# A change to a kernel

A Trainium2 kernel in raw Bass. Each change is traced through the code before it is run; then its result is given, and at the end why.

## The inputs

From the reference program:

~~~python
D_MODEL = 1024
BATCH = 1
SEQ = 512
DEPTH = 1
GLA_HEADS = 4
GLA_KEY_DIM = D_MODEL // 2
GLA_VALUE_DIM = D_MODEL
GLA_HEAD_K = GLA_KEY_DIM // GLA_HEADS
GLA_HEAD_V = GLA_VALUE_DIM // GLA_HEADS
GATE_RANK = 16
GATE_NORMALIZER = 16.0
CHUNK = 64
POOL_GROUPS = 4
POOL_WIDTH = D_MODEL // 2
POOL_GROUP_W = POOL_WIDTH // POOL_GROUPS
POOL_OUT_GROUP_W = D_MODEL // POOL_GROUPS
POOL_WINDOWS = (2, 4, 8, 16)
N_BRANCHES = 2
D_FF = -(-8 * D_MODEL // (3 * 256)) * 256
IN_WIDTH = 2 * GLA_KEY_DIM + 2 * GLA_VALUE_DIM + 2 * GATE_RANK + POOL_WIDTH + N_BRANCHES * D_MODEL
EPS = 1e-6
ATTN_HEADS = 8
ATTN_HEAD_DIM = 64
ATTN_WIDTH = ATTN_HEADS * ATTN_HEAD_DIM
DILATED_PATTERNS = ((128, 1), (512, 4), (2048, 16))
ATTN_BLOCK = 128
N_BUCKETS = 32
MAX_DISTANCE = 2048
NEG_INF = -1e30
HGRN_HEADS = 8
HGRN_KEY_DIM = 128
HGRN_VAL_DIM = 128
HGRN_FDIM = HGRN_HEADS * HGRN_KEY_DIM
HGRN_WIDTH = HGRN_HEADS * HGRN_VAL_DIM
HGRN_CHUNK = 64
_drawn_inputs = setup_inputs
def setup_inputs(seed=0):
    out = dict(first_inputs(seed))
    for name, value in second_inputs(seed + 1).items():
        if name != "x":
            out[name + "_2"] = value
    return out
def setup_inputs(seed=0):
    import zlib
    import numpy as np
    out = dict(_drawn_inputs(seed))
    spreads = {}
    factors = {'b_decay_fwd': 5.754,
     'b_decay_bwd': 5.541,
     'gla_norm': 3.584,
     'b_ada_2': 3.353,
     'norm_g_2': 2.896,
     'hgrn_onorm_g_2': 4.064,
     'hgrn_lb_2': 5.58}
    for name, (base, spread) in spreads.items():
        noise = np.random.default_rng([zlib.crc32(name.encode()), seed]).standard_normal(out[name].shape)
        drawn = base * np.exp(spread * noise) if base else spread * noise
        out[name] = __import__('jax').numpy.asarray(drawn.astype(out[name].dtype))
    for name, factor in factors.items():
        out[name] = (out[name] * factor).astype(out[name].dtype)
    return out
~~~

## The kernel

This version passes the check below. Parts that the changes do not touch are left out, as marked.

~~~python
import concourse.bass as bass
from concourse import mybir
from contextlib import ExitStack
import math
import numpy as np
P = 128
DM = 1024
L = 512
KT = DM // P
TT = L // P
GLA_HEADS, DK, DV, CHUNK = 4, 128, 256, 64
NCH = L // CHUNK
# ... lines 13 to 45 left out
HEAD_U = (1, 6, 9, 14, 17)
def value_unit(h):
    return HEAD_U[h // 2 * 2] + 2
def gate_unit(h):
    return HEAD_U[h + 1] - 1
# ... lines 51 to 99 left out
def build(nc, inp, out):
# ... lines 101 to 224 left out
    with ctx:
# ... lines 226 to 268 left out
        s_der = sem("der")
# ... lines 270 to 278 left out
        s_gex = sem("gex")
        s_gfin = sem("gfin")
        s_gmask = sem("gmask")
        s_go = sem("go")
        s_grs = sem("grs")
# ... lines 284 to 287 left out
        s_gt = sem("gt")
# ... lines 289 to 420 left out
        def head_slot(u):
            return (u + 1) % 2
# ... lines 423 to 471 left out
        def _(sp):
# ... lines 473 to 485 left out
            for h in range(GLA_HEADS):
                u = HEAD_U[h]
                load_pair(u, head_slot(u), w_in, C_Q + h * DK, C_K + h * DK)
# ... lines 489 to 492 left out
                load(u + 1, head_slot(u + 1), kview(w_in, C_GA + h * 256, 256))
                if h % 2 == 0:
                    for a in range(2):
                        v = value_unit(h) + a
                        load(v, head_slot(v), kview(w_in[a * L:(a + 1) * L, :], C_V + h * DV, 2 * DV), nk=KT // 2,
                             ncol=2 * DV)
                load(gate_unit(h), head_slot(gate_unit(h)), kview(w_in, C_R + h * DV, 256))
# ... lines 500 to 581 left out
        def _(act):
# ... lines 583 to 644 left out
            def head_evict_qk(h):
                for c, dst, sc in ((0, gq, DK ** -0.5), (1, gk, 1.0)):
                    b, full, _ = TL(HEAD_U[h], c)
# ... lines 648 to 651 left out
            for i in range(8):
                if i == 4:
                    head_evict_qk(0)
                    split_hi(act, 3, 0)
                if i == 7:
                    split_hi(act, 4, 1)
                    for c in range(2):
                        b, full, _ = TL(HEAD_U[0] + 1, c)
                        act.wait_ge(s_acc_full, full)
                        A(cols(sig_ga, c), acc[b][:, :], ACT.Copy).then_inc(s_acc_free[b], 1)
                act.wait_ge(s_up_mm, i + 1)
                if i > 1:
                    act.wait_ge(s_la, 2 * i - 2)
                t = lt[:, i % 2, :]
                A(t, M[i % 4][:, :], ACT.Abs, bias=vcol[:, R_BF + i:R_BF + i + 1]).then_inc(s_la_abs, 1)
                act.wait_ge(s_la_abs, i + 1)
                A(t, t, ACT.Exp, scale=-1.0).then_inc(s_la_exp, 1)
                act.wait_ge(s_la_exp, i + 1)
                A(t, t, ACT.Ln, bias=1.0).then_inc(s_la_ln, 1)
            act.wait_ge(s_bias_row, 2)
            act.dma_start(bias_dram, brow[:, :]).then_inc(s_bias_out, 16)
            act.wait_ge(s_lb, 3)
            A(lbt[:, 3:5, :], lbt[:, 3:5, :], ACT.Exp).then_inc(s_lb, 1)
            A(small[:, 24:32], vcol[:, R_C:R_C + KT], ACT.Sigmoid).then_inc(s_csig, 1)
            def head_evict_ga(h):
                for c in range(2):
                    b, full, _ = TL(HEAD_U[h] + 1, c)
                    act.wait_ge(s_acc_full, full)
                    A(cols(sig_ga, h * 2 + c), acc[b][:, :], ACT.Sigmoid).then_inc(s_acc_free[b], 1)
            def head_evict_v(h):
                for t in range(TT):
                    b, full, _ = TL(value_unit(h), t)
                    act.wait_ge(s_acc_full, full)
                    A(gv[:, :, t, :], acc[b][:, :].rearrange("p (h v) -> p h v", v=DV), ACT.Copy)\
                        .then_inc(s_acc_free[b], 1)
            def head_evict_r(h):
                for c in range(2):
                    b, full, _ = TL(gate_unit(h), c)
                    act.wait_ge(s_acc_full, full)
                    if later(h):
                        act.wait_ge(s_gfin, h * 2 + 1)
                    A(gr[:, c, :], acc[b][:, :], ACT.Sigmoid).then_inc(s_r_sig, 1)
            def derive(h):
                for d in range(2):
                    b = cols(b_all, h + 4 * d)
                    last = b.rearrange("p (n c) -> p n c", c=CHUNK)[:, :, CHUNK - 1 if d == 0 else 0]
                    act.wait_ge(s_b_ready, 8)
                    act.wait_ge(s_consts, 3)
                    if later(h * 6 + 3 * d):
                        act.wait_ge(s_der, h * 6 + 3 * d)
                    A(ex[:, 0, :], b, ACT.Exp, scale=1.0 / 16).then_inc(s_gex, 1)
                    A(ex[:, 1, :], b, ACT.Exp, scale=-1.0 / 16).then_inc(s_gex, 1)
                    A(gfac[:, d, 0, 1 - d::2], last[:, d::2], ACT.Exp, scale=1.0 / 16).then_inc(s_gdec, 1)
                    A(gfac[:, d, 1, d::2], last[:, 1 - d::2], ACT.Exp, scale=1.0 / 16).then_inc(s_gdec, 1)
                    act.wait_ge(s_gdf, h * 2 + d + 1)
                    A(ex[:, 2, :], ex[:, 2, :], ACT.Exp, scale=1.0 / 16).then_inc(s_gex, 1)
            def gla_squares(g):
                for j in range(2):
                    act.wait_ge(s_go, g * 2 + j + 1)
                    A(ex[:, j, :], M[j][:, :], ACT.Square).then_inc(s_gsq, 1)
            def gla_sum_hi(g):
                act.wait_ge(s_gsq_sum, g * 2 + 1)
                A(exh[:, :], ex[:, 0, :], ACT.Copy).then_inc(s_gsq, 1)
            def gla_rs(g):
                nc.scalar.preload_act_table_set(LN_EXP)
                act.wait_ge(s_gsum, g + 1)
                A(ex[:, 2, :], M[2][:, :], ACT.Ln, bias=eps_col[:, :]).then_inc(s_ln, 1)
                act.wait_ge(s_ln, g + 1)
                A(ex[:, 2, :], ex[:, 2, :], ACT.Exp, scale=-0.5).then_inc(s_grs, 1)
            def head_split(u):
                split_hi(act, u, head_slot(u))
            def gate_split(h):
                u = gate_unit(h)
                if h % 2 == 0:
                    act.wait_ge(s_out_half, h // 2 + 1)
                    split_hi(act, u, head_slot(u), lin=0)
                else:
                    head_split(u)
            for c in range(2):
                act.wait_ge(*moved(HEAD_U[0] + 1, c))
                A(cols(sig_ga, c), cols(sig_ga, c), ACT.Sigmoid).then_inc(s_first_gate, 1)
            act.wait_ge(s_bias_out, 16)
# ... lines 734 to 741 stand in the diff
                head_evict_qk(h)
                if h % 2 == 0:
                    head_split(value_unit(h))
                    head_evict_ga(h)
                    head_split(value_unit(h) + 1)
                    gate_split(h)
                    gla_squares(g)
                    gla_sum_hi(g)
                    head_evict_v(h)
                else:
                    gate_split(h)
                    head_evict_ga(h)
                if h % 2:
                    head_split(HEAD_U[h + 1])
                    gla_squares(g)
                    gla_sum_hi(g)
# ... lines 758 to 765 stand in the diff
                for c in range(2):
                    b, full, _ = TL(U_C, 2 * j + c)
                    act.wait_ge(s_acc_full, full)
                    act.wait_ge(s_upad_zero, 1)
                    A(upad[:, 2 * j + c, PAD:PAD + L], acc[b][:, :], ACT.Copy).then_inc(s_acc_free[b], 1)
            for j in range(4):
                if j < 3:
                    split_hi(act, U_C + 3 + j, (3 + j) % 2)
                else:
                    act.wait_ge(s_pw_in, 16)
                    act.wait_ge(s_b_ready, 8)
                    A(pwhi[:, :], pwraw[:, :], ACT.Copy).then_inc(s_unit_hi, 1)
                    split_hi(act, U_BR, 0, lin=first_tile(U_C + 5))
                if j == 0:
                    gla_squares(g)
                if j == 1:
                    gla_rs(g)
                if j == 2:
                    for m in range(NG):
                        act.wait_ge(s_gfin, 2 * GLA_HEADS + 1)
                        act.wait_ge(s_pooled, m + 1)
                        A(phi[:, m, :], upad[:, m, PAD:PAD + L], ACT.Copy).then_inc(s_p_hi, 1)
                    for k in range(KT):
                        A(ohi[:, k, :], o_all[:, k, :], ACT.Copy).then_inc(s_o_hi, 1)
                for c in range(2):
                    b, full, _ = TL(U_C, 4 + 2 * j + c)
                    act.wait_ge(s_acc_full, full)
                    act.wait_ge(s_der, 6 * GLA_HEADS)
                    A(gbm[:, 2 * j + c, :], acc[b][:, :], ACT.Sigmoid).then_inc(s_acc_free[b], 1)
                    if j == 0 and c == 0:
                        gla_sum_hi(g)
            for j in range(4):
                split_hi(act, U_BR + j + 1, (j + 1) % 2, lin=first_tile(U_POOL) if j == 0 else None)
                for c in range(2):
                    k = 2 * j + c
                    act.wait_ge(s_merged, k + 1)
                    A(mhi[:, k, :], sig_ga[:, k, :], ACT.Copy).then_inc(s_merge_hi, 1)
            act.wait_ge(s_merge_lo, KT)
            for j in range(4):
                for k in (2 * j, 2 * j + 1):
                    act.wait_ge(s_x_tr, KT + k + 1)
                    A(xres[:, k, :], M[k % 4][:, :], ACT.Copy).then_inc(s_x_res, 1)
                split_hi(act, U_OUT + j + 1, (U_OUT + j + 1) % 2)
                for k in (2 * j, 2 * j + 1):
                    act.wait_ge(*moved(U_OUT, k))
                    norm_square(0, k)
                    A(hhi[:, k, :], xres[:, k, :], ACT.Copy, scale=vcol[:, R_NF + k:R_NF + k + 1])\
                        .then_inc(s_norm_hi, 1)
            def ffn_split(i, j):
                v = U_FIN + 1 + j
                split_hi(act, v + i * 2, v % 2, lin=first_tile(v - 1) + i * 4)
            def ffn_tile(i, j):
                act.wait_ge(s_f_norm, i * 2 + j + 1)
                A(fsg[:, j, :], fsg[:, j, :], ACT.Sigmoid).then_inc(s_f_sig, 1)
                bu, _, free = TL(U_FIN, 2 * j + 1, 4, i)
                act.wait_ge(s_acc_free[bu], free + 1)
                A(cols(ahi, i * 2 + j), faa[:, j, :], ACT.Copy).then_inc(s_f_hi, 1)
            ffn_split(0, 0)
            norm_rs(0)
            ffn_split(0, 1)
            ffn_tile(0, 0)
            ffn_tile(0, 1)
            with act.Fori(1, FT // 2) as i:
                for j in range(2):
                    ffn_split(i, j)
                    ffn_tile(i, j)
            def ffn_out_split(i, j):
                v = U_FOUT + 1 + j
                split_hi(act, v + i * 4, v % 2, FT // 2 * P if j < 3 else 16 * P, lin=first_tile(v - 1) + i * 4)
            def ffn_out_squares(k):
                act.wait_ge(s_f_x, 2 * k + 2)
                act.wait_ge(s_norm_acc, k + nth(1))
                A(fsg[:, 0, :], cols(xres, k), ACT.Square).then_inc(s_norm_sq, 1)
                act.wait_ge(s_mid_acc, k + 1)
                A(fsg[:, 1, :], cols(xres, k), ACT.Square, scale=col(vcol, k + R_NFIN)).then_inc(s_mid_sq, 1)
            def ffn_out(i):
                for j in range(1, 4):
                    ffn_out_split(i, j)
                    if j == 2:
                        ffn_out_squares(i * 2)
# ... lines 846 to 1106 left out
        def _(dve):
# ... lines 1108 to 1110 left out
            def dve_low(u, slot, n=16 * P):
                dve.wait_ge(s_unit_lo, u)
                dve.wait_ge(s_unit_hi, u + 1)
                V.tensor_tensor(wlo[:, slot, 0:n], raw[:, slot, 0:n], whi[:, slot, 0:n].bitcast(f32), ALU.subtract)\
                    .then_inc(s_unit_lo, 1)
            for n, started in enumerate((s_gfin, s_a_out, s_apv, s_h_out, s_h_rs, s_unit_hi, s_unit_lo)):
# ... lines 1117 to 1151 left out
            def x_square(t):
                dve.wait_ge(s_x_in[t], 16)
                V.tensor_tensor_reduce(out=nht[:, :, :].rearrange("p a n -> p (a n)"), in0=xnat[:, t, :],
                                       in1=xnat[:, t, :], scale=1.0, scalar=0.0, op0=ALU.mult, op1=ALU.add,
                                       accum_out=xss[:, t:t + 1]).then_inc(s_x_sq, 1)
            def x_normalise(t):
                dve.wait_ge(s_x_rms, x_rms_done(t))
                V.tensor_scalar(xnat[:, t, :], xnat[:, t, :], xrs[:, t:t + 1], None, ALU.mult).then_inc(s_x_n, 1)
            x_square(1)
            x_normalise(0)
            x_normalise(1)
            dve.wait_ge(s_x_sq, 1)
            x_square(3)
            x_normalise(2)
            x_normalise(3)
            dve.wait_ge(s_cols, 1)
            for k in range(KT):
                dve.wait_ge(s_norm_hi, k + 1)
                V.scalar_tensor_tensor(hlo[:, k, :], x_bank(k)[:, :], vcol[:, R_NM + k:R_NM + k + 1],
                                       hhi[:, k, :].bitcast(f32), ALU.mult, ALU.subtract).then_inc(s_norm_lo, 1)
            dve.wait_ge(s_lr3, 2)
            V.tensor_tensor(lr3[LR:2 * LR, :], M[0][LR:2 * LR, :], lr3[LR:2 * LR, :].bitcast(f32), ALU.subtract)\
                .then_inc(s_lr3, 1)
            dve.wait_ge(s_cols, 2)
            for i in range(8):
                dve.wait_ge(s_la_abs, i + 1)
                m = M[i % 4]
                V.tensor_scalar(m[:, :], m[:, :], vcol[:, R_BF + i:R_BF + i + 1], 0.0, ALU.add, ALU.min)\
                    .then_inc(s_la, 1)
                dve.wait_ge(s_la_ln, i + 1)
                dve.wait_ge(s_la, 2 * i + 1)
                V.tensor_tensor(m[:, :], m[:, :], lt[:, i % 2, :], ALU.subtract).then_inc(s_la, 1)
                dve.wait_ge(s_la, 2 * i + 2)
                dve.wait_ge(s_rst, 2)
                o, a = (b_all[:, i, :], m[:, :]) if i < 4 else (b_all[:, i, ::-1], m[:, ::-1])
                V.tensor_tensor_scan(o, rst[:, :], a, 0.0, ALU.mult, ALU.add).then_inc(s_b_ready, 1)
            dve.wait_ge(s_cols, 2)
            lb0, lb1 = vcol[:, R_LB0:R_LB0 + 8], vcol[:, R_LB1:R_LB1 + 8]
            V.tensor_tensor(lbt[:, 2, :], lb0, lb1, ALU.max).then_inc(s_lb, 1)
            dve.wait_ge(s_lb, 1)
            V.tensor_tensor(lbt[:, 3, :], lb0, lbt[:, 2, :], ALU.subtract).then_inc(s_lb, 1)
            V.tensor_tensor(lbt[:, 4, :], lb1, lbt[:, 2, :], ALU.subtract).then_inc(s_lb, 1)
            dve.wait_ge(s_csig, 1)
            V.tensor_tensor(silu_c, vcol[:, R_C:R_C + KT], small[:, 24:32], ALU.mult).then_inc(s_silu_c, 1)
            dve.wait_ge(s_lb, 4)
            V.tensor_tensor(lbt[:, 5, :], lbt[:, 3, :], lbt[:, 4, :], ALU.add).then_inc(s_lb, 1)
            dve.wait_ge(s_lb, 5)
            V.reciprocal(lbt[:, 5, :], lbt[:, 5, :]).then_inc(s_lb, 1)
            dve.wait_ge(s_lb, 6)
            V.tensor_tensor(lbt[:, 0, :], lbt[:, 3, :], lbt[:, 5, :], ALU.mult).then_inc(s_lb, 1)
            dve.wait_ge(s_lb, 7)
            V.tensor_scalar(lbt[:, 1, :], lbt[:, 0, :], -1.0, 1.0, ALU.mult, ALU.add).then_inc(s_lb, 1)
            V.tensor_scalar(lbt[:, 2, :], lbt[:, 0, :], 1.0, -1.0, ALU.mult, ALU.add).then_inc(s_lb, 1)
            def gla_derive(h):
                dve.wait_ge(*moved(HEAD_U[h], 0))
                dve.wait_ge(*moved(HEAD_U[h], 1))
                dve.wait_ge(s_b_ready, 8)
                for d in range(2):
                    b = cols(b_all, h + 4 * d).rearrange("p (n c) -> p n c", c=CHUNK)
                    e = CHUNK - 1 if d == 0 else 0
                    last = b[:, :, e:e + 1].to_broadcast([P, NCH, CHUNK])
                    if later(h * 6 + 3 * d):
                        dve.wait_ge(s_der, h * 6 + 3 * d)
                    V.tensor_tensor(ex[:, 2, :].rearrange("p (n c) -> p n c", c=CHUNK), last, b, ALU.subtract)\
                        .then_inc(s_gdf, 1)
                    dve.wait_ge(s_gex, h * 6 + 3 * d + 1)
                    V.tensor_tensor(qe[:, d, :], gq[:, :], ex[:, 0, :], ALU.mult).then_inc(s_der, 1)
                    dve.wait_ge(s_gex, h * 6 + 3 * d + 2)
                    V.tensor_tensor(ke[:, d, :], gk[:, :], ex[:, 1, :], ALU.mult).then_inc(s_der, 1)
                    dve.wait_ge(s_gex, h * 6 + 3 * d + 3)
                    V.tensor_tensor(kd[:, d, :], gk[:, :], ex[:, 2, :], ALU.mult).then_inc(s_der, 1)
                for d in range(2):
                    dve.wait_ge(s_gdec, h * 4 + 2 * d + 2)
                    for out, src, c, done, n0 in ((qi, qe, 0, h * 6 + 3 * d + 1, 2 - 2 * d),
                                                  (kf, kd, 1, h * 6 + 3 * d + 3, 2 * d)):
                        dve.wait_ge(s_der, done)
                        n1 = n0 + NCH - 2
                        V.tensor_tensor(out[:, d, :].rearrange("p (n c) -> p n c", c=CHUNK)[:, n0:n1, :],
                                        src[:, d, :].rearrange("p (n c) -> p n c", c=CHUNK)[:, n0:n1, :],
                                        gfac[:, d, c, n0:n1].rearrange("p (n o) -> p n o", o=1)
# ... lines 1232 to 1239 stand in the diff
                for i in range(P // B):
                    for j in range(P // B):
                        src = [kf[i * B:(i + 1) * B, d, :].rearrange("p (t c) -> p t c", c=P)
                               [:, d:TT - 1 + d, j * B:(j + 1) * B] for d in range(2)]
                        dst = [kdT[j * B:(j + 1) * B, d, d:TT - 1 + d, i * B:(i + 1) * B] for d in range(2)]
                        V.transpose(dst[0], src[0])
                        last = V.transpose(dst[1], src[1])
                last.then_inc(s_kdT, 1)
            def head_r(h):
                for c in range(2):
                    b, _, _ = TL(gate_unit(h), c)
                    dve.wait_ge(s_r_sig, h * 2 + c + 1)
                    V.tensor_tensor(gr[:, c, :], gr[:, c, :], acc[b][:, :], ALU.mult).then_inc(s_acc_free[b], 1)
            def gla_mask(g):
                V.memset(ga_sc[:, :, :], 0.0).then_inc(s_gmask, 1)
                for d in range(2):
                    dve.wait_ge(s_gsc, g * 2 + d + 1)
                    dve.wait_ge(s_gmask, g * 3 + d + 1)
                    dve.wait_ge(s_masks, 1)
                    hold()
                    m = masks[:, d:d + 1, :].to_broadcast([P, TT, P])
                    V.copy_predicated(ga_sc[:, :, :], m, M[2 + d][:, :].rearrange("p (t c) -> p t c", c=P))\
                        .then_inc(s_gmask, 1)
            def gla_states(g):
                for n in range(TT - 1):
                    for d in range(2):
                        kv = state_bank(d, n)
                        dve.wait_ge(s_kv, g * 3 + (d + 1 if n < 2 else 3))
                        if n == 0:
                            V.tensor_copy(st[:, d, 0, :], kv).then_inc(s_gst, 1)
                        else:
                            t = n if d == 0 else TT - 1 - n
                            dve.wait_ge(s_gst, g * 6 + 2 * n + d - 1)
                            dve.wait_ge(s_gfac, g * 6 + 3 * d + 3)
                            V.scalar_tensor_tensor(st[:, d, n, :], st[:, d, n - 1, :], bdec[:, d, t:t + 1], kv,
                                                   ALU.mult, ALU.add).then_inc(s_gst, 1)
            def gla_square_sum(g):
                dve.wait_ge(s_gsq, g * 3 + 2)
                V.tensor_tensor(ex[:, 0, :], ex[:, 0, :], ex[:, 1, :], ALU.add).then_inc(s_gsq_sum, 1)
            def gla_sum_low(g):
                dve.wait_ge(s_gsq, g * 3 + 3)
                V.tensor_tensor(exl[:, :], ex[:, 0, :], exh[:, :].bitcast(f32), ALU.subtract).then_inc(s_gsq_sum, 1)
            def gla_final(g):
                dve.wait_ge(s_grs, g + 1)
                for j in range(2):
                    V.scalar_tensor_tensor(ex[:, j, :], M[j][:, :], col(vcol, g * 2 + (R_GN + j)), ex[:, 2, :],
                                           ALU.mult, ALU.mult).then_inc(s_gt, 1)
                for j in range(2):
                    b, _, free = TL(gate_unit(g), j)
                    dve.wait_ge(s_gt, g * 2 + j + 1)
                    dve.wait_ge(s_acc_free[b], free + 1)
# ... lines 1291 to 1306 stand in the diff
            n_adds = 0
            for m, w in enumerate(POOL_WINDOWS):
                if m == NG - 1:
                    gla_square_sum(g)
                dve.wait_ge(*moved(U_C, m))
                if m > 0:
                    dve.wait_ge(s_pool_mid, m)
                if m > 0:
                    dve.wait_ge(s_pool_side, m)
                if m > 0:
                    dve.wait_ge(s_pooled, m)
                src, n, step, flip = upad[:, m, :], L + 2 * PAD, 1, 0
                while step < w:
                    n -= step
                    dst = (ptmp, ptmp2)[flip][:, 0:n]
                    V.tensor_tensor(dst, src[:, 0:n], src[:, step:step + n], ALU.add).then_inc(s_pool_add, 1)
                    n_adds += 1
                    if m == NG - 1 and step == 1:
                        gla_sum_low(g)
                    dve.wait_ge(s_pool_add, n_adds)
                    src, flip, step = dst, 1 - flip, step * 2
                sums = src[:, PAD - w // 2:PAD - w // 2 + L]
                edges = (ptmp, ptmp2)[flip]
                dve.wait_ge(s_edge_in, 16)
                for side, c0 in ((0, 0), (1, L - PAD)):
                    V.tensor_tensor(edges[:, side * PAD:(side + 1) * PAD], sums[:, c0:c0 + PAD],
                                    edge[:, m, side * PAD:(side + 1) * PAD], ALU.mult).then_inc(s_pool_edge, 1)
                u = upad[:, m, PAD:PAD + L]
                V.scalar_tensor_tensor(u[:, PAD:L - PAD], sums[:, PAD:L - PAD], 1.0 / w, u[:, PAD:L - PAD],
                                       ALU.mult, ALU.subtract).then_inc(s_pool_mid, 1)
                dve.wait_ge(s_pool_edge, 2 * m + 2)
                for side, c0 in ((0, 0), (1, L - PAD)):
                    V.tensor_tensor(u[:, c0:c0 + PAD], edges[:, side * PAD:(side + 1) * PAD], u[:, c0:c0 + PAD],
                                    ALU.subtract).then_inc(s_pool_side if side == 0 else s_pooled, 1)
            gla_final(g)
            dve.wait_ge(s_gfin, 2 * GLA_HEADS + 1)
            for g in range(NG):
                dve.wait_ge(s_p_hi, g + 1)
                dve.wait_ge(s_pool_mid, g + 1)
                dve.wait_ge(s_pool_side, g + 1)
                dve.wait_ge(s_pooled, g + 1)
                V.tensor_tensor(plo[:, g, :], upad[:, g, PAD:PAD + L], phi[:, g, :].bitcast(f32), ALU.subtract)\
                    .then_inc(s_p_lo, 1)
            for k in range(KT):
                dve.wait_ge(s_o_hi, k + 1)
                V.tensor_tensor(olo[:, k, :], o_all[:, k, :], ohi[:, k, :].bitcast(f32), ALU.subtract)\
                    .then_inc(s_o_lo, 1)
            for k in range(KT):
                b, full, free = TL(U_POOL, k)
                dve.wait_ge(s_acc_full, full)
                dve.wait_ge(*moved(U_C, 4 + k))
                V.scalar_tensor_tensor(gbm[:, k, :], acc[b][:, :], vcol[:, R_PS + k:R_PS + k + 1], gbm[:, k, :],
                                       ALU.mult, ALU.mult).then_inc(s_acc_free[b], 1)
            for k in range(KT):
                b, full, free = TL(U_BR, k)
                dve.wait_ge(s_acc_full, full)
                V.tensor_tensor(sig_ga[:, k, :], sig_ga[:, k, :], acc[b][:, :], ALU.mult)\
                    .then_inc(s_acc_free[b], 1)
                dve.wait_ge(s_acc_free[b], free + 1)
                V.tensor_tensor(sig_ga[:, k, :], sig_ga[:, k, :], gbm[:, k, :], ALU.add).then_inc(s_merged, 1)
                dve.wait_ge(s_merge_hi, k + 1)
                V.tensor_tensor(mlo[:, k, :], sig_ga[:, k, :], mhi[:, k, :].bitcast(f32), ALU.subtract)\
                    .then_inc(s_merge_lo, 1)
            norm_zero(0)
            for k in range(KT):
                b, full, free = TL(U_OUT, k)
                dve.wait_ge(s_acc_full, full)
                dve.wait_ge(s_x_res, k + 1)
                V.tensor_tensor(xres[:, k, :], xres[:, k, :], acc[b][:, :], ALU.add).then_inc(s_acc_free[b], 1)
                norm_add(0, k)
                dve.wait_ge(s_norm_hi, nth(1) + k + 1)
                V.scalar_tensor_tensor(hlo[:, k, :], xres[:, k, :], vcol[:, R_NF + k:R_NF + k + 1],
                                       hhi[:, k, :].bitcast(f32), ALU.mult, ALU.subtract).then_inc(s_norm_lo, 1)
            def ada_tile(n, slot):
                w = ada[:, slot, :, :]
                dve.wait_ge(s_ada_in[slot], (n - slot) * 8 + 16)
                V.tensor_tensor(w, w, silu_c.rearrange("p (k o) -> p k o", o=1).to_broadcast([P, KT, P]), ALU.mult)\
                    .then_inc(s_ada_step, 1)
                dve.wait_ge(s_ada_step, n * 3 + 1)
                V.tensor_tensor(w[:, 0:4, :], w[:, 0:4, :], w[:, 4:8, :], ALU.add).then_inc(s_ada_step, 1)
# ... lines 1387 to 1391 left out
            def gate_up(i, lows, n=16 * P):
                for j in range(2):
# ... lines 1394 to 1409 left out
                    if j in lows:
                        dve_low(i * 2 + (U_FIN + 2 + j), j, n)
# ... lines 1412 to 1515 left out
            dve_low(U_VAL + 2, 0)
# ... lines 1517 to 1586 left out
            def hg_factors(g):
# ... lines 1588 to 1599 left out
                if not later(g):
                    dve_low(g * 2 + (U_HG + 3), 1)
# ... lines 1602 to 1614 left out
                if later(g):
                    dve_low(g * 2 + (U_HG + 3), 1)
# ... lines 1617 to 1740 left out
        def _(pool):
# ... lines 1742 to 1766 left out
            for u in range(3, U_POOL):
                if u in [HEAD_U[h + 1] + 1 for h in range(GLA_HEADS)]:
                    pool.wait_ge(s_unit_lo, u + 1)
                else:
                    split_lo(pool, u, head_slot(u))
# ... lines 1772 to 1790 left out
        def _(pe):
# ... lines 1792 to 1879 left out
            def head_tile(u, j):
                tile(u, j, head_slot(u), j)
# ... lines 1882 to 1902 left out
            def gla_scores(g):
                for d in range(2):
                    pe.wait_ge(s_der, g * 6 + 3 * d + 3)
                    if d == 0:
                        pe.wait_ge(s_gfin, g * 2 + 1)
# ... lines 1908 to 1917 left out
                        last = mm(M[2 + d][d * CHUNK:(d + 1) * CHUNK, far], kd[:, d, near], qe[:, d, far], start=True,
                                  stop=True, skip_group_check=True)
                        if t == TT - 1:
                            last.then_inc(s_gsc, 1)
            def gla_kv(g):
                pe.wait_ge(s_kdT, g + 1)
                for t in range(TT):
                    pe.wait_ge(*moved(value_unit(g), t))
                for d in range(2):
                    for n in range(2):
                        t = n if d == 0 else TT - 1 - n
                        last = mm(state_bank(d, n), kdT[:, d, t, :], gv[:, g % 2, t, :], start=True, stop=True,
                                  skip_group_check=True)
                    last.then_inc(s_kv, 1)
                pe.wait_ge(s_gmask, g * 3 + 3)
                for d in range(2):
                    t = 2 - d
                    last = mm(state_bank(d, 2), kdT[:, d, t, :], gv[:, g % 2, t, :], start=True, stop=True,
                              skip_group_check=True)
                last.then_inc(s_kv, 1)
            def gla_out(g):
                pe.wait_ge(s_gst, g * 6 + 6)
                for j in range(2):
                    js = slice(j * P, (j + 1) * P)
                    for t in range(TT):
                        mm(M[j][:, t * P:(t + 1) * P], gv[:, g % 2, t, js], ga_sc[:, t, :], start=(t == 0), stop=False,
                           skip_group_check=True)
                    for t in range(1, TT):
                        mm(M[j][:, t * P:(t + 1) * P], st[:, 0, t - 1, js], qi[:, 0, t * P:(t + 1) * P], start=False,
                           stop=False, skip_group_check=True)
                    for t in range(TT - 1):
                        last = mm(M[j][:, t * P:(t + 1) * P], st[:, 1, TT - 2 - t, js], qi[:, 1, t * P:(t + 1) * P],
                                  start=False, stop=(t == TT - 2), skip_group_check=True)
                    last.then_inc(s_go, 1)
            def gla_sum(g):
                pe.wait_ge(s_gsq_sum, g * 2 + 2)
                mm(M[2][:, :], mean_dv[:, :], exh[:, :], start=True, stop=False)
                mm(M[2][:, :], mean_dv[:, :], exl[:, :], start=False, stop=True).then_inc(s_gsum, 1)
            def head_values(h, a):
                u = value_unit(h) + a
                pe.wait_ge(s_unit_lo, u + 1)
                for t in range(TT):
                    b, _, free = TL(value_unit(h), t)
                    if a == 0:
                        pe.wait_ge(s_acc_free[b], free)
                    ts = slice(t * P, (t + 1) * P)
                    for k in range(KT // 2):
                        kk, ws = a * (KT // 2) + k, slice(k * L, (k + 1) * L)
                        h_, l_ = whi[:, head_slot(u), ws], wlo[:, head_slot(u), ws]
                        mm(acc[b][:, :], hhi[:, kk, ts], h_, start=(kk == 0), stop=False)
                        mm(acc[b][:, :], hhi[:, kk, ts], l_, start=False, stop=False)
                        last = mm(acc[b][:, :], hlo[:, kk, ts], h_, start=False, stop=(kk == KT - 1))
                    if a == 1:
                        last.then_inc(s_acc_full, 1)
                if a == 0:
                    last.then_inc(s_out_half, 1)
            def head_iteration(h):
                g, u = h - 1, HEAD_U[h]
                if h > 0:
                    pe.wait_ge(s_unit_lo, u + 1)
                    head_tile(u, 0)
                    head_tile(u, 1)
                    gla_scores(g)
                pe.wait_ge(s_unit_lo, u + 2)
                head_tile(u + 1, 0)
                if h == 0:
                    decay(4)
                    decay(5)
                elif h % 2:
                    gla_kv(g)
                head_tile(u + 1, 1)
                if h == 0:
                    decay(6)
                    decay(7)
                elif h % 2:
                    gla_out(g)
                else:
                    gla_kv(g)
                if h % 2 == 0:
                    head_values(h, 0)
# ... lines 1998 to 2006 stand in the diff
                head_iteration(h)
            g = GLA_HEADS - 1
            pe.wait_ge(s_unit_lo, U_C + 1)
            for j in range(2):
                tile(U_C, j, 0, j)
            gla_scores(g)
            pe.wait_ge(s_unit_lo, U_C + 1 + 1)
            b, _, free = TL(U_C, 2)
            pe.wait_ge(s_acc_free[b], free)
            pe_part(b, 1, 0, 0, KT)
            tile(U_C, 3, 1, 1)
            gla_kv(g)
            for m in range(2, 6):
                pe.wait_ge(s_unit_lo, U_C + m + 1)
                tile(U_C, 2 * m, m % 2, 0)
                if m == 2:
                    gla_out(g)
                tile(U_C, 2 * m + 1, m % 2, 1)
                if m == 2:
                    gla_sum(g)
            pe.wait_ge(s_unit_lo, U_POOL + 1)
            for gr_ in range(NG):
                pe.wait_ge(s_p_lo, gr_ + 1)
                for j in range(2):
                    b, _, free = TL(U_POOL, 2 * gr_ + j)
                    if later(free):
                        pe.wait_ge(s_acc_free[b], free)
                    ws = slice(gr_ * 2 * P + j * P, gr_ * 2 * P + (j + 1) * P)
                    mm(acc[b][:, :], pwhi[:, ws], phi[:, gr_, :], start=True, stop=False)
                    mm(acc[b][:, :], pwhi[:, ws], plo[:, gr_, :], start=False, stop=False)
                    mm(acc[b][:, :], pwlo[:, ws], phi[:, gr_, :], start=False, stop=True)\
                        .then_inc(s_acc_full, 1)
            pe.wait_ge(s_o_lo, KT)
            units(U_BR, 4, ohi, olo)
            for t in range(TT):
                pe.wait_ge(s_x_in[t], 32)
            pe.wait_ge(s_gfin, 2 * GLA_HEADS + 1)
            for m in range(4):
                for k in (2 * m, 2 * m + 1):
                    if k >= 4:
                        pe.wait_ge(s_x_res, k - 3)
                    for t in range(TT):
                        last = nc.tensor.transpose(M[k % 4][:, t * P:(t + 1) * P], xnat[:, t, k * P:(k + 1) * P],
                                                   ident[:, :])
                    last.then_inc(s_x_tr, 1)
                units(U_OUT + m, 1, mhi, mlo, ready=s_merge_lo if m == 0 else None)
            def ada_tile(n, slot):
                pe.wait_ge(s_ada_sum, n + 1)
                mm(M[2][:, ds(n, 1)], ada[:, slot, 0, :], one_col[:, :], start=True, stop=True,
                   skip_group_check=True).then_inc(s_ada_used, 1)
            def gate_up(i, j):
                pe.wait_ge(s_unit_lo, i * 2 + U_FIN + j + 1)
                tile(U_FIN, 2 * j, j, 0, 4, i)
                tile(U_FIN, 2 * j + 1, j, 1, 4, i)
                ada_tile(i * 2 + j, j)
            units(U_FIN, 1, ready=s_norm_lo, base=nth(1))
            norm_mean(0)
            pe.wait_ge(s_unit_lo, U_FIN + 2)
            tile(U_FIN, 2, 1, 0, 4)
            ada_tile(0, 0)
            tile(U_FIN, 3, 1, 1, 4)
            ada_tile(1, 1)
            with pe.Fori(1, FT // 2) as i:
                for j in range(2):
                    gate_up(i, j)
            def ffn_out(i, j):
                half = FT // 2
                ks = slice(j % 2 * half, (j % 2 + 1) * half)
                pe.wait_ge(s_unit_lo, i * 4 + U_FOUT + j + 1)
                if j < 2:
                    pe.wait_ge(s_f_lo, (j + 1) * half)
                tile(U_FOUT, j, j % 2, 0, 4, i, nk=half, ncol=P, xh=ahi[:, ks, :], xl=alo[:, ks, :])
            for j in range(4):
                ffn_out(0, j)
            ada_tile(FT, 0)
            ada_tile(FT + 1, 1)
            with pe.Fori(1, 3) as i:
                for j in range(4):
                    ffn_out(i, j)
            for j in range(3):
# ... lines 2087 to 2362 left out
~~~

## The check

Each version is built for the chip and then run in the instruction-level simulator with its race detector on. The run must end, and the outputs must be finite and agree with the reference within bounds. A version can fail by a data race, a semaphore race, a deadlock, NaN or inf, wrong values, a read of memory that it has not written, or a refusal by the build. The simulator fills memory that was never written with NaN and refuses most reads of bytes that still belong to an earlier tile. The race detector takes semaphore waits and drains, with what follows from them, as order. Queue order serves between TensorE's matmuls and transposes, except in the row-tile case below; on another engine it does not order a compute instruction's write after an earlier compute instruction's read, whatever the distance. It also counts as data races, when nothing orders them, two engines on one PSUM bank and 32-partition quadrant, reads included; two matmuls from different row tiles of one tiling mode into one bank and quadrant; and two Pool instructions in which different Q7 cores both read or both write the same 16 partitions, the cores being counted from each operand's start partition. A wait on an engine's compute instruction covers its earlier compute instructions. Most reads of SBUF or PSUM bytes last written under another tensor's name are refused, padding included.

## Change 1, to the kernel above

~~~diff
--- before.py
+++ after.py
@@ -734,8 +734,8 @@
             gate_split(0)
             head_evict_v(0)
             head_split(HEAD_U[1])
+            derive(0)
             head_evict_r(0)
-            derive(0)
             for h in range(1, GLA_HEADS):
                 g = h - 1
                 head_split(HEAD_U[h] + 1)
@@ -758,8 +758,8 @@
                 else:
                     head_split(HEAD_U[h + 1])
                 gla_rs(g)
+                derive(h)
                 head_evict_r(h)
-                derive(h)
             g = GLA_HEADS - 1
             for j in range(2):
                 split_hi(act, U_C + j + 1, (j + 1) % 2)
@@ -1232,8 +1232,6 @@
                                         .to_broadcast([P, NCH - 2, CHUNK]), ALU.mult).then_inc(s_gfac, 1)
                     V.tensor_tensor(bdec[:, d, :], gfac[:, d, 0, 1 - d::2], gfac[:, d, 1, d::2], ALU.mult)\
                         .then_inc(s_gfac, 1)
-                dve_low(HEAD_U[h + 1] + 1, head_slot(HEAD_U[h + 1] + 1))
-                gla_key_transposes(h)
             def gla_key_transposes(h):
                 dve.wait_ge(s_gfac, h * 6 + 5)
                 B = 32
@@ -1291,16 +1289,20 @@
                     V.tensor_tensor(cols(o_all, g * 2 + j), ex[:, j, :], gr[:, j, :], ALU.mult)\
                         .then_inc(s_gfin, 1)
             V.memset(upad[:, :, :], 0.0).then_inc(s_upad_zero, 1)
+            gla_derive(0)
+            gla_key_transposes(0)
             head_r(0)
-            gla_derive(0)
+            dve_low(HEAD_U[1] + 1, head_slot(HEAD_U[1] + 1))
             for h in range(1, GLA_HEADS):
                 gla_mask(h - 1)
                 gla_states(h - 1)
                 gla_square_sum(h - 1)
                 gla_sum_low(h - 1)
                 gla_final(h - 1)
+                gla_derive(h)
                 head_r(h)
-                gla_derive(h)
+                dve_low(HEAD_U[h + 1] + 1, head_slot(HEAD_U[h + 1] + 1))
+                gla_key_transposes(h)
             g = GLA_HEADS - 1
             gla_mask(g)
             gla_states(g)
@@ -1998,9 +2000,11 @@
                     if h > 0:
                         gla_out(g)
                     head_values(h, 1)
+                if h > 0 and h % 2 == 0:
+                    gla_sum(g)
                 pe.wait_ge(s_unit_lo, gate_unit(h) + 1)
                 head_tile(gate_unit(h), 0)
-                if h > 0:
+                if h % 2:
                     gla_sum(g)
                 head_tile(gate_unit(h), 1)
             for h in range(GLA_HEADS):
~~~

### Trace

1. Hunks in order.
 - ACT, head 0: `derive(0)` moves before `head_evict_r(0)`. Touches `ex`, `gfac`, `gr`, and s_gex, s_gdec, s_r_sig.
 - ACT, heads 1 to 3: `derive(h)` moves before `head_evict_r(h)`, directly after `gla_rs(g)`.
 - DVE: `dve_low` and `gla_key_transposes` leave `gla_derive`.
 - DVE, driver: head 0 runs derive, transposes, `head_r`, `dve_low`. Later heads run derive, `head_r`, `dve_low`, transposes. Touches `gr`, acc banks, `wlo`, `kdT`.
 - PE: for h=2, `gla_sum(1)` moves before the gate unit's wait and first tile. Touches M[2] and s_gsum.

2. Head 0 on ACT and DVE. `derive(0)` waits for s_b_ready 8, s_consts 3, for d=1 also s_der 3, and, per direction, `s_gdf` 1 then 2. DVE reaches `gla_derive(0)` after the qk evictions, which ACT issued earlier. DVE's `qe` multiply waits for s_gex 1, and its next subtraction, into `ex[:, 2, :]` for d=1, waits for s_der 3. Neither engine needs `s_r_sig` here. No earlier GLA tail holds `ex`. Head 0 closes.

3. Does moving `dve_low` make a cycle? HEAD_U[1]+1 is 7, so DVE waits for s_unit_lo 7 and s_unit_hi 8. ACT splits unit 7 at the top of h=1, after `head_evict_r(0)`. That eviction needs PE's gate tiles, not DVE's low half of unit 7. `head_r(0)` is ahead of `dve_low` on DVE and gets its s_r_sig 1 and 2 from that eviction. At h=1 the unit is 10, split at the top of h=2; `gla_key_transposes(1)` comes behind it, and PE needs `kdT` only in `gla_kv(1)`, after the first tile of unit 10 or later. No cycle appears in the printed lines.

4. Can `gla_sum(1)` stall PE at h=2? It waits for `s_gsq_sum` 4. DVE makes that from s_gsq 5 and 6, which ACT makes after s_go 3 and 4. PE issued `gla_out(1)` before `head_values(2, 1)`. ACT's preceding `gate_split(2)` needs s_out_half 2, incremented by `head_values(2, 0)`, also earlier. None needs the gate tile. M[2] was read by `gla_mask(1)` before DVE's square sum, so the wait covers that read too. This closes.

5. Heads 1 to 3 on ACT: what now protects `ex[:, 0, :]` from the previous head's tail? For h=1, g=0, `gla_rs(0)` ends with `A(ex[:, 2, :], ...).then_inc(s_grs, 1)`. DVE's `gla_final(0)` begins with `dve.wait_ge(s_grs, g + 1)`, then writes `ex[:, 0, :]` and `ex[:, 1, :]` from M[0] and M[1], and after s_gt 1 and 2 reads them back into `o_all`, each with `.then_inc(s_gfin, 1)`.

6. ACT's next instructions are now those of `derive(1)`, d=0. Its waits are s_b_ready 8, s_consts 3 and `act.wait_ge(s_der, 6)`. The six s_der increments of `gla_derive(0)` are all before `gla_final(0)` in DVE order, so the value 6 says nothing about that tail. Then `A(ex[:, 0, :], b, ACT.Exp, scale=1.0 / 16)` and the same into `ex[:, 1, :]` issue at once. Their first wait on new DVE work is `s_gdf` 3, which comes after both writes.

7. Was something ordering this before? `head_evict_r(1)` has `act.wait_ge(s_gfin, h * 2 + 1)`, value 3. s_gfin is in the list of started semaphores, and the final waits of 2*GLA_HEADS+1 = 9 agree with a start of 1 plus two per head. So 3 means both products of `gla_final(0)` finished. That wait stood before `derive(1)` and now stands after it. The suspicion is confirmed, not closed: both engines are released by the end of `gla_rs(0)` and write `ex[:, 0, :]` unordered. The same holds at h=2 (s_der 12, s_gfin 5) and h=3 (18, 7).

8. Does another edge help, in the reverse direction? `gla_final(0)` waits for s_grs, s_gt and the gate's s_acc_free, none incremented by the Exp instructions. DVE waits for s_gex 7 only in `gla_derive(1)`, afterwards. The `ex[:, 2, :]` slice is safer: ACT's in-place Exp waits for s_gdf 3, after DVE's tail. Slices 0 and 1 have no such edge.

9. Consequence for values: an ACT Exp landing before DVE's tail would be overwritten and feed a normalised output into `qe`; landing in between, it would corrupt `o_all`. That is secondary, since the unordered pair exists on any schedule.

10. Weighing: head 0, the DVE reordering and the PE move show no cycle. The moved `derive(h)` outruns its only s_gfin wait, so the forecast is a data race on `ex[:, 0, :]` (and `ex[:, 1, :]`) between ACT's Exp of head 1 and DVE's `gla_final(0)`. Wrong values would follow only after that.

Verdict before the run: it fails with a data race (chance of passing: 3 in 100).

### Result

The version failed with a data race.

~~~text
RaceCondition: Single-core race (core 0)
WRITE(ex_102) without proper synchronization with prior op WRITE(ex_102) which is Activation instruction #93, but this WRITE is only synchronized with Activation instructions through #92.
Prior Instruction I-720 : ACT Activation wait:S[der]>=6 out=[dt.float32@ex_102_set:[[1536, 128], [1, 512]]] in=[dt.float32@b_all_87_set+512:[[4096, 128], [1, 512]], 0, 0.0625, 0] func=ActivationFunctionType.Exp  update:S[gex]++1
Current Instruction I-2107 : DVE TensorScalarPtr wait:S[grs]>=1 out=[dt.float32@ex_102_set:[[1536, 128], [1, 512]]] in=[dt.float32@mid0_set:[[512, 128], [1, 512]], dt.float32@vcol_60_set+8:[[128, 128], [1, 1]], dt.float32@ex_102_set+1024:[[1536, 128], [1, 512]]] op0=AluOpType.mult reverse0=False op1=AluOpType.mult reverse1=False apply_transpose=False is_tensor_scalar_addr=False is_scalar_tensor_tensor=True is_tensor_tensor_scan=False negate_second_output=False  update:S[gt]++1
~~~

## Trying a fix

Steps 5 to 8 found it: I-720, waiting only for `der` 6, is the first Exp of `derive(1)`; I-2107, waiting for `grs` 1, is the first product of `gla_final(0)`. `derive(h)` must itself wait for s_gfin `h * 2 + 1`, before its first Exp.

~~~diff
--- before.py
+++ after.py
@@ -693,4 +693,6 @@
                     A(gr[:, c, :], acc[b][:, :], ACT.Sigmoid).then_inc(s_r_sig, 1)
             def derive(h):
+                if later(h):
+                    act.wait_ge(s_gfin, h * 2 + 1)
                 for d in range(2):
                     b = cols(b_all, h + 4 * d)
~~~

The values 3, 5 and 7 order every Exp of heads 1 to 3 after both products of the previous tail, and after DVE's earlier reads of `gfac`. No cycle appears: `gla_final(h - 1)` needs `gla_rs(h - 1)` and `head_r(h - 1)`, both earlier, and precedes `gla_derive(h)`. The wait in `head_evict_r` stays, now redundant but harmless. The remaining risk is a slot or bank dependence in left-out lines, exposed by the moved `dve_low` or the earlier `gla_sum(1)`; it looks small. Chance of passing: 90 in 100.

The patched version passed the check.

The run confirms that the wait closes the race and brings no deadlock; the version was not run on a chip. The patch cures the fault and gives up the overlap of the Exps with `gla_final(h - 1)`. The slice `ex[:, 0, :]` alone needs only `h * 2`. "Must itself wait" is too strong: the driver could wait between `gla_rs(g)` and `derive(h)`.

## Why change 1 failed

Before the change, `head_evict_r(h)` stood first, and its s_gfin wait, needed for `gr`, also kept `derive(h)` off `ex` until `gla_final(h - 1)` had finished.

The deciding rule is in the Trainium skill's big-picture page: engines run in parallel and only semaphores order them, unsynced access to the same memory being a real hazard. A chip could therefore get wrong `qe` or `o_all`; not run.

The trace in hindsight. The forecast was right. Step 7 decided it, with step 6: the s_gfin wait used to precede `derive(h)`, and s_der 6 does not cover `gla_final(0)`.

Steps 2 and 3 rest partly on the left-out bodies of `moved` and `split_hi`. Step 7's start of 1 rests on a left-out loop body, supported by the printed final wait of 9. The patched version's pass, with the other edits in place, bears out, for the check, the finding of steps 3 and 4 that there is no cycle. Step 9's wrong values were not run.

To carry over. When a block is moved ahead of another on one engine's queue, list the waits in the block it overtakes and check which of its own buffers they protected. Here a wait written for `gr` also guarded `ex`.
